# A change to a kernel

A Trainium2 kernel in Tile. Each change is traced through the code before it is run; then its result is given, and at the end why.

## The inputs

From the reference program:

~~~python
D_MODEL = 1024
BATCH = 1
SEQ = 256
DEPTH = 2
N_HEADS = 8
KV_HEADS = 2
GROUP = N_HEADS // KV_HEADS
HEAD_DIM = 64
Q_DIM = N_HEADS * HEAD_DIM
KV_DIM = KV_HEADS * HEAD_DIM
WINDOW = 128
BLOCK = 128
NUM_BUCKETS = 32
MAX_DISTANCE = 128
CONV_DIM = 512
CONV_WIDTH = 31
N_BRANCHES = 2
GATE_DIM = N_BRANCHES * D_MODEL
IN_DIM = Q_DIM + 2 * KV_DIM + 2 * CONV_DIM + GATE_DIM
D_FF = 2816
PLE_DIM = 256
NEG_INF = -1e9
kernel_name = "hybrid_gated_swa_conformer_encoder"
_drawn_inputs = setup_inputs
def setup_inputs(seed: int = 0) -> dict:
    key = jax.random.key(seed)
    ks = jax.random.split(key, 26)
    f32 = jnp.float32
    def w(k, shape, fan_in):
        return jax.random.normal(k, shape, f32) * (fan_in ** -0.5)
    def gain(k, shape):
        return 1.0 + 0.02 * jax.random.normal(k, shape, f32)
    L, D = DEPTH, D_MODEL
    return {
        "x": jax.random.normal(ks[0], (BATCH, SEQ, D), f32),
        "p": jax.random.normal(ks[1], (DEPTH, BATCH, SEQ, PLE_DIM), f32),
        "rel_bias": 0.1 * jax.random.normal(ks[2], (NUM_BUCKETS, N_HEADS), f32),
        "norm_ffn1": gain(ks[3], (L, D)),
        "w_ffn1_in": w(ks[4], (L, D, 2 * D_FF), D),
        "w_ffn1_out": w(ks[5], (L, D_FF, D), D_FF),
        "norm_mix": gain(ks[6], (L, D)),
        "w_in": w(ks[7], (L, D, IN_DIM), D),
        "q_norm": gain(ks[8], (L, HEAD_DIM)),
        "k_norm": gain(ks[9], (L, HEAD_DIM)),
        "sink": 0.5 * jax.random.normal(ks[10], (L, N_HEADS), f32),
        "conv_w": w(ks[11], (L, CONV_WIDTH, CONV_DIM), CONV_WIDTH),
        "conv_b": 0.02 * jax.random.normal(ks[12], (L, CONV_DIM), f32),
        "conv_ln_g": gain(ks[13], (L, CONV_DIM)),
        "conv_ln_b": 0.02 * jax.random.normal(ks[14], (L, CONV_DIM), f32),
        "w_attn_out": w(ks[15], (L, Q_DIM, D), Q_DIM),
        "w_conv_out": w(ks[16], (L, CONV_DIM, D), CONV_DIM),
        "w_o": w(ks[17], (L, D, D), D),
        "norm_ffn2": gain(ks[18], (L, D)),
        "w_ffn2_in": w(ks[19], (L, D, 2 * D_FF), D),
        "w_ffn2_out": w(ks[20], (L, D_FF, D), D_FF),
        "norm_pe": gain(ks[21], (L, D)),
        "w_pe_gate": w(ks[22], (L, D, D), D),
        "w_pe_proj": w(ks[23], (L, PLE_DIM, D), PLE_DIM),
    }
def setup_inputs(seed=0):
    import zlib
    import numpy as np
    out = dict(_drawn_inputs(seed))
    spreads = {}
    factors = {'rel_bias': 8.0,
     'norm_ffn1': 5.686,
     'norm_mix': 6.101,
     'q_norm': 8.0,
     'k_norm': 8.0,
     'sink': 8.0,
     'conv_b': 14.215,
     'conv_ln_g': 18.909,
     'conv_ln_b': 24.563,
     'norm_ffn2': 6.232,
     'norm_pe': 64.0}
    for name, (base, spread) in spreads.items():
        noise = np.random.default_rng([zlib.crc32(name.encode()), seed]).standard_normal(out[name].shape)
        drawn = base * np.exp(spread * noise) if base else spread * noise
        out[name] = __import__('jax').numpy.asarray(drawn.astype(out[name].dtype))
    for name, factor in factors.items():
        out[name] = (out[name] * factor).astype(out[name].dtype)
    return out
~~~

## The kernel

This version passes the check below.

~~~python
import math
from contextlib import ExitStack
import concourse.bass as bass
import concourse.tile as tile
from concourse import mybir
from concourse.masks import make_identity
from concourse._compat import with_exitstack
F32 = mybir.dt.float32
F32R = mybir.dt.float32r
AF = mybir.ActivationFunctionType
ALU = mybir.AluOpType
AX = mybir.AxisListType
P = 128
T = 256
D = 1024
KD = D // P
L = 2
FF = 2816
KF = FF // P
HD = 64
QD = 512
CD = 512
KC = CD // P
TAPS = 31
PAD = TAPS // 2
GROUP = 4
NH = 8
PLE = 256
NREL = 512
NEG = -1e9
LOOK = 6
RAW_BUFS = 4
BACKGROUND = 800
WEIGHTS_LAG = 100
ATTN = 7
W_BUFS = 7
class Weights:
    def __init__(self, tc, raw_pool, w_pool):
        self.tc, self.nc = tc, tc.nc
        self.raw_pool, self.w_pool = raw_pool, w_pool
        self.units, self.specs = [], []
        self.raw, self.ready, self.held, self.hooks = {}, {}, {}, []
        self.next_load = self.next_prep = self.next_get = 0
        self.rest, self.pin, self.lag = 0, None, 0
    def unit(self, k, n, sources):
        self.units.append((k, n, sources))
        return len(self.units) - 1
    def spec(self, k, n, pieces):
        self.specs.append((k, n, pieces, False))
    def raw_spec(self, unit, k, c0, n):
        self.specs.append((k, n, [(unit, 0, c0, 0, n)], True))
    def limit(self):
        held = [p[0] for s in self.specs[self.next_get : self.next_prep] if s[3] for p in s[2]]
        return min(held) + RAW_BUFS - 1 if held else len(self.units) - 1
    def load_upto(self, u):
        while self.next_load <= min(u, self.limit(), len(self.units) - 1):
            k, n, sources = self.units[self.next_load]
            t = self.raw_pool.tile([P, KD * 256], F32, name="raw", tag="raw")
            v = t[:, : k * n].rearrange("p (k n) -> p k n", n=n)
            for place, src in sources:
                self.nc.sync.dma_start(place(v), src)
            self.raw[self.next_load] = v
            self.next_load += 1
    def prep_upto(self, i):
        nc = self.nc
        while self.next_prep <= min(i, len(self.specs) - 1):
            k, n, pieces, as_is = self.specs[self.next_prep]
            for u, *_ in pieces:
                self.load_upto(u + RAW_BUFS - 2)
                if u >= self.next_load:
                    return
            if as_is:
                ((u, k0, s0, _, w),) = pieces
                self.ready[self.next_prep] = self.raw[u][:, k0 : k0 + k, s0 : s0 + w]
                self.next_prep += 1
                continue
            hi = self.w_pool.tile([P, KD * P], F32R, name="w_hi")
            lo = self.w_pool.tile([P, KD * P], F32R, name="w_lo")
            hv = hi[:, : k * n].rearrange("p (k n) -> p k n", n=n)
            lv = lo[:, : k * n].rearrange("p (k n) -> p k n", n=n)
            for u, k0, s0, d0, w in pieces:
                src = self.raw[u][:, k0 : k0 + k, s0 : s0 + w]
                parts = (
                    nc.scalar.copy(out=hv[:, :, d0 : d0 + w], in_=src),
                    nc.vector.tensor_tensor(
                        out=lv[:, :, d0 : d0 + w],
                        in0=src,
                        in1=hv[:, :, d0 : d0 + w].bitcast(F32),
                        op=ALU.subtract,
                    ),
                )
                if self.pin:
                    for ins in parts:
                        self.pin(ins)
                    self.pin = None
            self.ready[self.next_prep] = (hv, lv)
            self.next_prep += 1
    def later(self, n, fn):
        self.hooks.append((self.next_get + n - 1, fn))
    def finish(self):
        for _, fn in self.hooks:
            fn()
        self.hooks = []
    def get(self):
        i = self.next_get
        due = [fn for at, fn in self.hooks if at <= i]
        self.hooks = [h for h in self.hooks if h[0] > i]
        for fn in due:
            fn()
        p0 = self.tc.cur_priority
        self.tc.cur_priority = p0 + self.lag
        self.prep_upto(i + LOOK - self.rest)
        self.tc.cur_priority = p0
        self.next_get += 1
        return self.ready.pop(i)
@with_exitstack
def encoder_kernel(ctx: ExitStack, tc: tile.TileContext, a: dict, out: bass.AP):
    nc = tc.nc
    PS = bass.MemoryType.PSUM
    const = ctx.enter_context(tc.tile_pool(name="const", bufs=1))
    raw_pool = ctx.enter_context(tc.tile_pool(name="raw_pool", bufs=RAW_BUFS))
    w_pool = ctx.enter_context(tc.tile_pool(name="w_pool", bufs=W_BUFS))
    gap0 = ctx.enter_context(tc.tile_pool(name="gap0", bufs=1))
    xp = ctx.enter_context(tc.tile_pool(name="xp", bufs=1))
    tmp = ctx.enter_context(tc.tile_pool(name="tmp", bufs=2))
    gap1 = ctx.enter_context(tc.tile_pool(name="gap1", bufs=1))
    for gap in (gap0, gap1):
        nc.gpsimd.memset(gap.tile([P, 16], F32, name="gap"), 0.0)
    dram = ctx.enter_context(tc.tile_pool(name="dram", bufs=1, space=bass.MemoryType.DRAM))
    mmp = ctx.enter_context(tc.tile_pool(name="mmp", bufs=4, space=PS))
    atp = ctx.enter_context(tc.tile_pool(name="atp", bufs=2, space=PS))
    def mm_tile(name):
        return mmp.tile([P, 512], F32, name=name, tag="mm")
    def at_tile(name):
        return atp.tile([P, 1024], F32, name=name, tag="at")
    ident = const.tile([P, P], F32, name="ident")
    make_identity(nc, ident)
    x_ld = raw_pool.tile([P, 2, D], F32, name="x_ld", tag="raw")
    xv = a["x"][0].rearrange("(t p) d -> p t d", p=P)
    for i in range(4):
        s = slice(i * 256, (i + 1) * 256)
        nc.sync.dma_start(x_ld[:, :, s], xv[:, :, s])
    col = {}
    par = const.tile([P, 96], F32, name="par")
    def load_params(tile_, rows, load):
        r0 = 0
        for name in rows:
            if name in ("q_norm", "k_norm"):
                for hf in range(2):
                    load(tile_[r0 : r0 + L, hf * HD : (hf + 1) * HD], a[name])
                r0 += L
                continue
            n = a[name].shape[1] // P
            load(tile_[r0 : r0 + L * n, :], a[name].rearrange("l (k p) -> (l k) p", p=P))
            r0 += L * n
    def place_params(tile_, rows, c0):
        r0 = 0
        for name in rows:
            n = 1 if name in ("q_norm", "k_norm") else a[name].shape[1] // P
            col[name] = (c0 + r0, n)
            r0 += L * n
        ps = at_tile("ps_par")
        nc.tensor.transpose(ps[:, :r0], tile_[:r0, :], ident[:r0, :r0])
        nc.scalar.copy(out=par[:, c0 : c0 + r0], in_=ps[:, :r0])
        return c0 + r0
    rows_first = const.tile([L * KD, P], F32, name="rows_first")
    load_params(rows_first, ("norm_ffn1",), nc.scalar.dma_start)
    ws = Weights(tc, raw_pool, w_pool)
    def whole(v):
        return v
    def cols_unit(w, k, c0, n):
        return ws.unit(k, n, [(whole, w[: k * P, c0 : c0 + n].rearrange("(k p) n -> p k n", p=P))])
    def ffn_specs(w_in, w_out, quick=False):
        for j in range(KF // 2):
            if quick and j == 0:
                for c in range(2):
                    for c0 in (0, FF):
                        u = cols_unit(w_in, KD, c0 + c * P, P)
                        ws.spec(KD, P, [(u, 0, 0, 0, P)])
                continue
            ug = cols_unit(w_in, KD, j * 256, 256)
            uu = cols_unit(w_in, KD, FF + j * 256, 256)
            for c in range(2):
                ws.spec(KD, P, [(ug, 0, c * P, 0, P)])
                ws.spec(KD, P, [(uu, 0, c * P, 0, P)])
        for f in range(KD // 2):
            us = [
                ws.unit(n, 256, [(whole, w_out[k0 * P : (k0 + n) * P, f * 256 : (f + 1) * 256].rearrange("(k p) n -> p k n", p=P))])
                for k0, n in KGROUPS
            ]
            for c in range(2):
                for u, (_, n) in zip(us, KGROUPS):
                    ws.spec(n, P, [(u, 0, c * P, 0, P)])
    KGROUPS = [(0, 8), (8, 7), (15, 7)]
    def mix_specs(l):
        w = a["w_in"][l]
        c0 = QD + 2 * P
        def conv_specs(j, n):
            uv = cols_unit(w, KD, c0 + j * P, n * P)
            ug = cols_unit(w, KD, c0 + CD + j * P, n * P)
            for c in range(n):
                ws.spec(KD, P, [(uv, 0, c * P, 0, P)])
                ws.spec(KD, P, [(ug, 0, c * P, 0, P)])
        conv_specs(0, 2)
        ukv = cols_unit(w, KD, QD, 256)
        for i in range(2):
            ws.spec(KC, 256, [(ukv, i * KC, 0, 0, 256)])
        for i in range(2):
            uq = cols_unit(w[i * KC * P : (i + 1) * KC * P], KC, 0, QD)
            for k in range(0, KC, 2):
                ws.spec(2, QD, [(uq, k, 0, 0, QD)])
        conv_specs(2, 2)
        g0 = QD + 2 * P + 2 * CD
        for j in range(8):
            u = cols_unit(w, KD, g0 + j * 256, 256)
            for c in range(2):
                ws.spec(KD, P, [(u, 0, c * P, 0, P)])
        w = a["w_attn_out"][l]
        for j in range(2):
            src = w[:, j * 512 : (j + 1) * 512].rearrange("(v c p) n -> v p c n", v=2, p=HD)
            u = ws.unit(KC, 512, [
                (lambda v: v[0:HD], src[0]),
                (lambda v: v[HD : 2 * HD], src[1]),
            ])
            for c in range(2):
                ws.raw_spec(u, KC, c * 256, 256)
        w = a["w_conv_out"][l]
        for j in range(2):
            u = cols_unit(w, KC, j * 512, 512)
            for c in range(2):
                ws.raw_spec(u, KC, c * 256, 256)
        w = a["w_o"][l]
        for j in range(4):
            u = cols_unit(w, KD, j * 256, 256)
            for c in range(2):
                ws.spec(KD, P, [(u, 0, c * P, 0, P)])
    def pe_specs(l):
        up = cols_unit(a["w_pe_proj"][l], 2, 0, 1024)
        for c in range(2):
            ws.spec(2, 512, [(up, 0, c * 512, 0, 512)])
        for j in range(4):
            u = cols_unit(a["w_pe_gate"][l], KD, j * 256, 256)
            for c in range(2):
                ws.spec(KD, P, [(u, 0, c * P, 0, P)])
    for l in range(L):
        ffn_specs(a["w_ffn1_in"][l], a["w_ffn1_out"][l], quick=l == 0)
        mix_specs(l)
        ffn_specs(a["w_ffn2_in"][l], a["w_ffn2_out"][l])
        pe_specs(l)
    ones_d = const.tile([P, P], F32, name="ones_d")
    nc.gpsimd.memset(ones_d, 1.0 / D)
    eps6 = const.tile([P, 1], F32, name="eps6")
    nc.gpsimd.memset(eps6, 1e-6)
    eps5 = const.tile([P, 1], F32, name="eps5")
    nc.gpsimd.memset(eps5, 1e-5)
    def pcol(name, l, k):
        c0, n = col[name]
        return par[:, c0 + l * n + k : c0 + l * n + k + 1]
    def mm3(ps, w, x, first=True, last=True, k0=0, x_k0=0, n_k=None, cols=slice(0, P)):
        (wh, wl), (xh, xl) = w, x
        n_k = wh.shape[1] if n_k is None else n_k
        for k in range(n_k):
            kx = x_k0 + k
            f, e = first and k == 0, last and k == n_k - 1
            nc.tensor.matmul(ps, wh[:, k0 + k, cols], xh[:, kx, :], start=f, stop=False)
            nc.tensor.matmul(ps, wh[:, k0 + k, cols], xl[:, kx, :], start=False, stop=False)
            nc.tensor.matmul(ps, wl[:, k0 + k, cols], xh[:, kx, :], start=False, stop=e)
    def pair(name, x, fresh):
        if not fresh:
            ps = mm_tile(name).rearrange("p (c t) -> p c t", c=2)
            return ps, [lambda c=c: mm3(ps[:, c, :], ws.get(), x) for c in range(2)]
        ps = at_tile(name).rearrange("p (c t) -> p c t", c=2)[:, :, :T]
        w = []
        def start(c):
            w.append(ws.get())
            mm3(ps[:, c, :], w[c], x, last=False, n_k=KD - 1)
        def end():
            start(1)
            for c in range(2):
                mm3(ps[:, c, :], w[c], x, first=False, k0=KD - 1, x_k0=KD - 1, n_k=1)
        return ps, [lambda: start(0), end]
    x32 = xp.tile([P, KD, T], F32, name="x32", tag="x32")
    def new_x(tag, name):
        return (
            xp.tile([P, KD, T], F32R, name=name + "h", tag=tag + "h"),
            xp.tile([P, KD, T], F32R, name=name + "l", tag=tag + "l"),
        )
    pending = []
    def flush():
        while pending and gate.ready:
            pending.pop(0)()
    def flush_urgent():
        with tc.high_priority(offset=300):
            flush()
    def group(products, evac):
        for i, fn in enumerate(products):
            fn()
            if i == 0:
                flush()
        pending.append(evac)
    def rsqrt_of(ps, eps, name, **kw):
        sd = tmp.tile([P, T], F32, name="sd", bufs=1)
        nc.scalar.activation(out=sd, in_=ps, func=AF.Sqrt, bias=eps)
        r = tmp.tile([P, T], F32, name=name, **kw)
        nc.vector.reciprocal(out=r, in_=sd)
        return r
    def newton(r, v, n):
        t = tmp.tile([P, n], F32, name="nwt", tag=f"nwt{n}")
        nc.gpsimd.tensor_tensor(out=t, in0=r, in1=r, op=ALU.mult)
        nc.gpsimd.tensor_tensor(out=t, in0=t, in1=v, op=ALU.mult)
        nc.gpsimd.tensor_scalar(out=t, in0=t, scalar1=-0.5, scalar2=1.5, op0=ALU.mult, op1=ALU.add)
        nc.gpsimd.tensor_tensor(out=r, in0=r, in1=t, op=ALU.mult)
    def table(func):
        tc.keep_in_program_order(nc.scalar.preload_act_table(func))
    class gate:
        ready = True
    class Stat:
        def __init__(self):
            self.acc = None
        def add(self, src):
            if self.acc is None:
                self.acc = tmp.tile([P, T], F32, name="sq_acc", bufs=1)
                nc.scalar.activation(out=self.acc, in_=src, func=AF.Square)
                return
            sq = tmp.tile([P, T], F32, name="sq")
            nc.scalar.activation(out=sq, in_=src, func=AF.Square)
            nc.gpsimd.tensor_tensor(out=self.acc, in0=self.acc, in1=sq, op=ALU.add)
        def finish(self, after, tokens=False):
            gate.ready = False
            ws.later(after, lambda: self.done(tokens))
            return self
        def done(self, tokens):
            ps = mm_tile("ps_stat")
            nc.tensor.matmul(ps[:, :T], ones_d, self.acc, start=True, stop=True)
            if tokens:
                for t in range(2):
                    nc.tensor.matmul(
                        ps[:, T + 2 * t : T + 2 * t + 2], self.acc[:, t * P : (t + 1) * P], ones_d[:, 0:2],
                        start=True, stop=True,
                    )
            gate.ready = True
            self.r = rsqrt_of(ps[:, :T], eps6, "r_x", bufs=1)
            if tokens:
                m = ps[:, T : T + 4]
                sd = tmp.tile([P, 4], F32, name="sd_tok")
                nc.scalar.activation(out=sd, in_=m, func=AF.Sqrt, bias=eps6)
                self.r_tok = tmp.tile([P, 4], F32, name="r_tok")
                nc.vector.reciprocal(out=self.r_tok, in_=sd)
                self.eps_tok = tmp.tile([P, 4], F32, name="eps_tok")
                nc.vector.tensor_scalar(
                    out=self.eps_tok, in0=m, scalar1=1e-6, scalar2=1e-6, op0=ALU.add, op1=ALU.mult
                )
    def emit_x(k, gain, xn, stat):
        src = x32[:, k, :]
        nc.scalar.activation(out=xn[0][:, k, :], in_=src, func=AF.Copy, scale=gain)
        nc.vector.scalar_tensor_tensor(
            out=xn[1][:, k, :], in0=src, scalar=gain, in1=xn[0][:, k, :].bitcast(F32),
            op0=ALU.mult, op1=ALU.subtract,
        )
        stat.add(src)
    def bcast(r, n):
        return r.unsqueeze(1).broadcast_to([P, n, T])
    def split(dst, src, c=None):
        hi, lo = dst
        nc.scalar.copy(out=hi, in_=src)
        nc.vector.tensor_tensor(out=lo, in0=src, in1=hi.bitcast(F32), op=ALU.subtract)
    x_cur = new_x("xa", "x0")
    stat = Stat()
    with tc.manual_schedule(engines={mybir.EngineType.Activation, mybir.EngineType.DVE}):
        n_par = place_params(rows_first, ("norm_ffn1",), 0)
        xT = {}
        def keep_x(k):
            copy = nc.scalar.copy if k % 2 else nc.vector.tensor_copy
            copy(out=x32[:, k, :], in_=xT[k])
        for k in range(KD):
            xT[k] = (mm_tile if 2 <= k < 6 else at_tile)("ps_xt")[:, :T]
            for t in range(2):
                nc.tensor.transpose(xT[k][:, t * P : (t + 1) * P], x_ld[:, t, k * P : (k + 1) * P], ident)
            gain = pcol("norm_ffn1", 0, k)
            xh, xl = (x[:, k, :] for x in x_cur)
            nc.scalar.activation(out=xh, in_=xT[k], func=AF.Copy, scale=gain)
            nc.vector.scalar_tensor_tensor(
                out=xl, in0=xT[k], scalar=gain, in1=xh.bitcast(F32), op0=ALU.mult, op1=ALU.subtract
            )
            if k >= 2:
                keep_x(k - 2)
        ws.prep_upto(0)
        keep_x(KD - 2)
        keep_x(KD - 1)
        ws.prep_upto(1)
        for k in range(KD):
            stat.add(x32[:, k, :])
    r_cur = stat.finish(5)
    late = {}
    rows_late = ("norm_mix", "norm_ffn2", "norm_pe", "conv_b", "conv_ln_g", "conv_ln_b", "q_norm", "k_norm")
    def late_loads(hp):
        def load(dst, src):
            tc.keep_in_program_order(nc.sync.dma_start(dst, src))
        rows = hp.tile([80, P], F32, name="rows_late")
        load_params(rows, rows_late, load)
        cw_ld = hp.tile([TAPS * KC, L, P], F32, name="cw_ld")
        for l in range(L):
            load(cw_ld[:, l, :], a["conv_w"][l].rearrange("t (c p) -> (t c) p", p=P))
        onehot = hp.tile([33, NREL], F32, name="onehot")
        load(onehot, a["onehot"])
        rb = const.tile([33, NH], F32, name="rb")
        nc.gpsimd.memset(rb[32:33, :], NEG)
        load(rb[0:32, :], a["rel_bias"])
        sink = const.tile([P, L * NH], F32, name="sink")
        load(sink, a["sink"].rearrange("l h -> (l h)").partition_broadcast(P))
        late["sink"] = sink
        late["ld"] = rows, cw_ld, onehot, rb
    def late_params():
        place_params(late["ld"][0], rows_late, n_par)
    def late_tables(hp):
        rows, cw_ld, onehot, rb = late.pop("ld")
        cw = const.tile([P, L, TAPS, KC], F32, name="cw")
        for l in range(L):
            ps = at_tile("ps_cw")
            nc.tensor.transpose(ps[:, : TAPS * KC], cw_ld[:, l, :], ident[: TAPS * KC, : TAPS * KC])
            nc.scalar.copy(out=cw[:, l].rearrange("p t c -> p (t c)"), in_=ps[:, : TAPS * KC])
        late["cw"] = cw
        kg = const.tile([P, L], F32, name="kg")
        cq, ck = col["q_norm"][0], col["k_norm"][0]
        nc.vector.scalar_tensor_tensor(
            out=kg, in0=par[:, cq : cq + L], scalar=HD ** -0.5, in1=par[:, ck : ck + L], op0=ALU.mult, op1=ALU.mult
        )
        late["kg"] = kg
        ps = at_tile("ps_rb")
        nc.tensor.matmul(ps[:NH, :NREL], rb, onehot, start=True, stop=True)
        tb = hp.tile([NH, NREL], F32, name="tb")
        nc.vector.tensor_copy(tb, ps[:NH, :NREL])
        late["tb"] = tb
    def late_write():
        tb_d = dram.tile([NH, NREL], F32, name="tb_d")
        tc.keep_in_program_order(nc.sync.dma_start(tb_d, late.pop("tb")))
        late["tb_d"] = tb_d
    def late_bias():
        bias = const.tile([P, NH, 3 * P], F32, name="bias")
        base = late.pop("tb_d")[:, :]
        skew = bass.AP(base.tensor, base.offset, [[1, P], [NREL, NH], [1, 3 * P]])
        tc.keep_in_program_order(nc.sync.dma_start(bias, skew))
        late["bias"] = bias
    def ffn(hp, l, x_in, stat_in, gain_name, xn, stat, hooks):
        h = (
            hp.tile([P, KF, T], F32R, name="h_hi"),
            hp.tile([P, KF, T], F32R, name="h_lo"),
        )
        def gate_up(j):
            ps, products = pair("ps_gu", x_in, j == 0)
            def evac():
                gu = tmp.tile([P, 2, T], F32, name="gu")
                nc.vector.tensor_tensor(
                    out=gu, in0=ps, in1=bcast(stat_in.r, 2), op=ALU.mult
                )
                sg = tmp.tile([P, T], F32, name="sg")
                nc.scalar.activation(out=sg, in_=gu[:, 0, :], func=AF.Silu)
                hh = tmp.tile([P, T], F32, name="hh")
                nc.vector.tensor_tensor(out=hh, in0=sg, in1=gu[:, 1, :], op=ALU.mult)
                split((h[0][:, j, :], h[1][:, j, :]), hh)
            group(products, evac)
        def down(f):
            ps = mm_tile("ps_fo")
            def evac():
                nc.vector.scalar_tensor_tensor(
                    out=x32[:, f, :], in0=ps[:, :T], scalar=0.5, in1=x32[:, f, :], op0=ALU.mult, op1=ALU.add
                )
                emit_x(f, pcol(gain_name, l, f), xn, stat)
            group(
                [
                    lambda i=i, k0=k0: mm3(ps[:, :T], ws.get(), h, first=i == 0, last=i == 2, x_k0=k0)
                    for i, (k0, n) in enumerate(KGROUPS)
                ],
                evac,
            )
        for j in range(KF):
            if j in hooks:
                hooks[j]()
            gate_up(j)
        for f in range(KD):
            down(f)
        flush_urgent()
    def mix(l, u, st, xn, stat):
        cw, kg, bias, sink = (late[n] for n in ("cw", "kg", "bias", "sink"))
        with tc.tile_pool(name="mix_pool", bufs=1) as mp:
            nc.gpsimd.memset(mp.tile([P, 8], F32, name="gap"), 0.0)
            cpad = mp.tile([P, KC, T + 2 * PAD], F32, name="cpad", tag="cpad")
            nc.gpsimd.memset(cpad[:, :, 0:PAD], 0.0)
            nc.gpsimd.memset(cpad[:, :, PAD + T :], 0.0)
            y = mp.tile([P, KC, T], F32, name="y")
            background = tc.cur_priority + BACKGROUND
            ws.lag = WEIGHTS_LAG
            def tap(i, t):
                src = cpad[:, i, t : t + T]
                w = cw[:, l, t, i : i + 1]
                if t == 0:
                    nc.vector.tensor_scalar(
                        out=y[:, i, :], in0=src, scalar1=w, scalar2=pcol("conv_b", l, i), op0=ALU.mult, op1=ALU.add
                    )
                else:
                    nc.vector.scalar_tensor_tensor(
                        out=y[:, i, :], in0=src, scalar=w, in1=y[:, i, :], op0=ALU.mult, op1=ALU.add
                    )
            def conv_in(i):
                ps, products = pair("ps_c", u, i == 0)
                def evac():
                    cc = tmp.tile([P, 2, T], F32, name="gu")
                    nc.vector.tensor_tensor(
                        out=cc, in0=ps, in1=bcast(st.r, 2), op=ALU.mult
                    )
                    sg = tmp.tile([P, T], F32, name="sg")
                    nc.scalar.activation(out=sg, in_=cc[:, 1, :], func=AF.Sigmoid)
                    nc.vector.tensor_tensor(out=cpad[:, i, PAD : PAD + T], in0=sg, in1=cc[:, 0, :], op=ALU.mult)
                    p0 = tc.cur_priority
                    for t in range(TAPS):
                        tc.cur_priority = background + KC * t + i
                        tap(i, t)
                    tc.cur_priority = p0
                group(products, evac)
            for i in range(2):
                conv_in(i)
            vt = mp.tile([P, 2, P], F32, name="vt")
            kn = mp.tile([P, 2, P], F32, name="kn")
            kT = mp.tile([P, T], F32, name="kT")
            def head_norms(ps, heads):
                n = 2 * heads
                ms = tmp.tile([P, n], F32, name="ms", tag=f"ms{n}", bufs=1)
                r = tmp.tile([P, n], F32, name="rh", tag=f"rh{n}", bufs=1)
                for t in range(2):
                    for h in range(heads):
                        junk = tmp.tile([P, HD], F32, name="junk")
                        nc.scalar.activation(
                            out=junk, in_=ps[:, t, h * HD : (h + 1) * HD], func=AF.Square, scale=HD ** -0.5,
                            accum_out=ms[:, t * heads + h : t * heads + h + 1],
                        )
                for t in range(2):
                    s = slice(t * heads, (t + 1) * heads)
                    nc.gpsimd.tensor_scalar(
                        out=ms[:, s], in0=ms[:, s], scalar1=st.eps_tok[:, 2 * t : 2 * t + 1], scalar2=None, op0=ALU.add
                    )
                nc.scalar.activation(out=r, in_=ms, func=AF.Sqrt)
                nc.vector.reciprocal(out=r, in_=r)
                newton(r, ms, n)
                return r
            def keys_values():
                ps = at_tile("ps_kv").rearrange("p (t n) -> p t n", t=2)
                def half(i):
                    wh, wl = ws.get()
                    for t in range(2):
                        ts = slice(t * P, (t + 1) * P)
                        for k in range(KC):
                            kx = i * KC + k
                            o_ = ps[:, t, 0 : 2 * P]
                            nc.tensor.matmul(o_, u[0][:, kx, ts], wh[:, k, :], start=kx == 0, stop=False)
                            nc.tensor.matmul(o_, u[0][:, kx, ts], wl[:, k, :], start=False, stop=False)
                            nc.tensor.matmul(o_, u[1][:, kx, ts], wh[:, k, :], start=False, stop=kx == KD - 1)
                def evac():
                    for t in range(2):
                        nc.scalar.activation(
                            out=vt[:, t, :], in_=ps[:, t, P : 2 * P], func=AF.Copy,
                            scale=st.r_tok[:, 2 * t : 2 * t + 1],
                        )
                    rk = head_norms(ps, 2)
                    for t in range(2):
                        for h in range(2):
                            s = slice(h * HD, (h + 1) * HD)
                            nc.scalar.activation(
                                out=kn[:, t, s], in_=ps[:, t, s], func=AF.Copy,
                                scale=rk[:, 2 * t + h : 2 * t + h + 1],
                            )
                    ws.later(5, turn)
                def turn():
                    pt = mm_tile("ps_kt")
                    for t in range(2):
                        nc.tensor.transpose(pt[:, t * P : (t + 1) * P], kn[:, t, :], ident)
                    nc.scalar.activation(out=kT, in_=pt[:, :T], func=AF.Copy, scale=kg[:, l : l + 1])
                group([lambda i=i: half(i) for i in range(2)], evac)
            keys_values()
            qn = mp.tile([P, 2, GROUP, 2, HD], F32, name="qn", tag="sqq")
            qT = mp.tile([P, GROUP, T], F32, name="qT")
            def queries():
                ps = at_tile("ps_q").rearrange("p (t n) -> p t n", t=2)
                def part(i):
                    wh, wl = ws.get()
                    for t in range(2):
                        ts = slice(t * P, (t + 1) * P)
                        for k in range(2):
                            kx = 2 * i + k
                            o_ = ps[:, t, :]
                            nc.tensor.matmul(o_, u[0][:, kx, ts], wh[:, k, :], start=kx == 0, stop=False)
                            nc.tensor.matmul(o_, u[0][:, kx, ts], wl[:, k, :], start=False, stop=False)
                            nc.tensor.matmul(o_, u[1][:, kx, ts], wh[:, k, :], start=False, stop=kx == KD - 1)
                def evac():
                    rq = head_norms(ps, NH)
                    for t in range(2):
                        for h in range(NH):
                            nc.scalar.activation(
                                out=qn[:, t, h % GROUP, h // GROUP, :], in_=ps[:, t, h * HD : (h + 1) * HD],
                                func=AF.Copy, scale=rq[:, t * NH + h : t * NH + h + 1],
                            )
                    ws.later(4, turn)
                def turn():
                    pt = at_tile("ps_qt").rearrange("p (c t) -> p c t", c=GROUP)
                    for c in range(GROUP):
                        for t in range(2):
                            nc.tensor.transpose(
                                pt[:, c, t * P : (t + 1) * P], qn[:, t, c].rearrange("p v d -> p (v d)"), ident
                            )
                    for c in range(0, GROUP, 2):
                        nc.scalar.copy(
                            out=qT[:, c : c + 2, :].rearrange("p c (t q) -> p (c t) q", q=P),
                            in_=pt[:, c : c + 2, :].rearrange("p c (t q) -> p (c t) q", q=P)[:, :, ::-1],
                        )
                group([lambda i=i: part(i) for i in range(4)], evac)
            queries()
            o = mp.tile([P, GROUP, T], F32, name="o")
            sc = {}
            o_ps = {}
            def scores(qb, v):
                ps = at_tile("ps_s").rearrange("p (c k) -> p c k", c=GROUP)
                s = mp.tile([P, GROUP, T], F32, name="s", tag="s", bufs=2)
                for c in range(GROUP):
                    nc.tensor.matmul(
                        ps[:, c, :],
                        qT[v * HD : (v + 1) * HD, c, qb * P : (qb + 1) * P],
                        kT[v * HD : (v + 1) * HD, :],
                        start=True, stop=True,
                    )
                off = P - qb * P
                nm = tmp.tile([P, GROUP], F32, name="nm")
                for c in range(GROUP):
                    hd = l * NH + v * GROUP + c
                    nc.vector.tensor_tensor_reduce(
                        out=s[:, c, :], in0=ps[:, c, :], in1=bias[:, v * GROUP + c, off : off + T],
                        scale=1.0, scalar=sink[:, hd : hd + 1], op0=ALU.add, op1=ALU.max,
                        accum_out=nm[:, c : c + 1],
                    )
                nc.gpsimd.tensor_scalar(out=nm, in0=nm, scalar1=-1.0, scalar2=None, op0=ALU.mult)
                den = tmp.tile([P, GROUP], F32, name="den")
                for c in range(GROUP):
                    nc.scalar.activation(
                        out=s[:, c, :], in_=s[:, c, :], func=AF.Exp, bias=nm[:, c : c + 1],
                        accum_out=den[:, c : c + 1],
                    )
                hs = slice(l * NH + v * GROUP, l * NH + (v + 1) * GROUP)
                es = tmp.tile([P, GROUP], F32, name="es")
                nc.gpsimd.tensor_tensor(out=es, in0=nm, in1=sink[:, hs], op=ALU.add)
                nc.scalar.activation(out=es, in_=es, func=AF.Exp)
                nc.gpsimd.tensor_tensor(out=den, in0=den, in1=es, op=ALU.add)
                nc.vector.reciprocal(out=den, in_=den)
                for c in range(GROUP):
                    nc.scalar.activation(out=s[:, c, :], in_=s[:, c, :], func=AF.Copy, scale=den[:, c : c + 1])
                sc[qb, v] = s
            def attend(qb, v):
                s = sc.pop((qb, v))
                ps = at_tile("ps_pt").rearrange("p (b c q) -> p b c q", b=2, c=GROUP)
                for b in range(2):
                    for c in range(GROUP):
                        nc.tensor.transpose(ps[:, b, c, :], s[:, c, b * P : (b + 1) * P], ident)
                pT = mp.tile([P, 2, GROUP * P], F32, name="pTs", tag="pTs", bufs=2)
                nc.scalar.copy(out=pT, in_=ps.rearrange("p b c q -> p b (c q)"))
                sc[qb, v] = pT
            def gather(qb, v):
                pT = sc.pop((qb, v))
                if v == 0:
                    o_ps[qb] = mm_tile("ps_o")
                for b in range(2):
                    nc.tensor.matmul(
                        o_ps[qb][v * HD : (v + 1) * HD, :],
                        vt[:, b, v * HD : (v + 1) * HD], pT[:, b, :],
                        start=b == 0, stop=b == 1,
                    )
                if v == 1:
                    ov = o_ps.pop(qb).rearrange("p (c q) -> p c q", c=GROUP)
                    nc.scalar.copy(out=o[:, :, qb * P : (qb + 1) * P], in_=ov[:, :, ::-1])
            for at, fn in (
                (0, lambda: scores(0, 0)), (1, lambda: scores(0, 1)),
                (3, lambda: attend(0, 0)), (4, lambda: scores(1, 0)), (5, lambda: attend(0, 1)),
                (5, lambda: gather(0, 0)), (6, lambda: scores(1, 1)), (7, lambda: gather(0, 1)),
                (8, lambda: attend(1, 0)), (10, lambda: attend(1, 1)), (10, lambda: gather(1, 0)),
                (12, lambda: gather(1, 1)),
            ):
                ws.later(at + ATTN, fn)
            for i in range(2, KC):
                conv_in(i)
            g = mp.tile([P, 2 * KD, T], F32, name="g")
            def gates(i):
                ps, products = pair("ps_g", u, False)
                def evac():
                    nc.vector.tensor_tensor(out=g[:, i : i + 2, :], in0=ps, in1=bcast(st.r, 2), op=ALU.mult)
                group(products, evac)
            def squash(i):
                gs = g[:, i : i + 4, :]
                tc.keep_in_program_order(nc.scalar.activation(out=gs, in_=gs, func=AF.Sigmoid))
            for i in range(0, 2 * KD, 2):
                gates(i)
                if i == 12:
                    for k in (0, 4, 8):
                        squash(k)
            def products(ps, x):
                w = ws.get()
                for c in range(2):
                    for k in range(KC):
                        nc.tensor.matmul(
                            ps[:, c * T : (c + 1) * T], w[:, k, c * P : (c + 1) * P], x[:, k, :],
                            start=k == 0, stop=k == KC - 1,
                        )
            def attn_out(f):
                ps = mm_tile("ps_ao")
                def evac():
                    gs = g[:, f : f + 2, :]
                    nc.vector.tensor_tensor(out=gs, in0=ps.rearrange("p (c t) -> p c t", c=2), in1=gs, op=ALU.mult)
                group([lambda: products(ps, o)], evac)
            yn = mp.tile([P, 2, CD], F32, name="yn", tag="sqq")
            def ln_by_token():
                mv = tmp.tile([P, 2, 2], F32, name="mv")
                ps = []
                for t in range(2):
                    ps.append(mm_tile("ps_yt"))
                    for i in range(KC):
                        nc.tensor.transpose(ps[t][:, i * P : (i + 1) * P], y[:, i, t * P : (t + 1) * P], ident)
                    six = tmp.tile([P, 6], F32, name="six")
                    nc.vector.bn_stats(out=six, in_=ps[t])
                    nc.vector.bn_aggr(out=mv[:, t, :], in_=six)
                rs = tmp.tile([P, 2], F32, name="rs")
                nc.scalar.activation(out=rs, in_=mv[:, :, 1], func=AF.Sqrt, bias=eps5)
                nc.vector.reciprocal(out=rs, in_=rs)
                table(AF.Silu)
                for t in range(2):
                    nc.vector.tensor_scalar(
                        out=yn[:, t, :], in0=ps[t], scalar1=mv[:, t, 0:1], scalar2=rs[:, t : t + 1],
                        op0=ALU.subtract, op1=ALU.mult,
                    )
            def ln_by_channel():
                for i in range(0, KC, 2):
                    ps = mm_tile("ps_yc").rearrange("p (f t) -> p f t", f=2)
                    for f in range(2):
                        for t in range(2):
                            nc.tensor.transpose(
                                ps[:, f, t * P : (t + 1) * P], yn[:, t, (i + f) * P : (i + f + 1) * P], ident
                            )
                    for f in range(2):
                        nc.scalar.activation(
                            out=y[:, i + f, :], in_=ps[:, f, :], func=AF.Silu,
                            scale=pcol("conv_ln_g", l, i + f), bias=pcol("conv_ln_b", l, i + f),
                        )
            for i in range(KC):
                if i == 1:
                    ln_by_token()
                if i == 3:
                    ln_by_channel()
                attn_out(2 * i)
                if i == 0:
                    squash(12)
            ym = [
                (
                    mp.tile([P, KC, T], F32R, name=f"ym_h{i}", tag="s", bufs=2),
                    mp.tile([P, KC, T], F32R, name=f"ym_l{i}", tag="pTs", bufs=2),
                )
                for i in range(2)
            ]
            def conv_out(f):
                ps = mm_tile("ps_co")
                def evac():
                    gs = g[:, KD + f : KD + f + 2, :]
                    nc.vector.tensor_tensor(out=gs, in0=ps.rearrange("p (c t) -> p c t", c=2), in1=gs, op=ALU.mult)
                    nc.vector.tensor_tensor(out=gs, in0=gs, in1=g[:, f : f + 2, :], op=ALU.add)
                    yh, yl = ym[f // KC]
                    split((yh[:, f % KC : f % KC + 2, :], yl[:, f % KC : f % KC + 2, :]), gs)
                group([lambda: products(ps, y)], evac)
            for f in range(0, KD, 2):
                conv_out(f)
            flush()
            def mix_out(f, n):
                ps = at_tile("ps_wo").rearrange("p (c t) -> p c t", c=2)[:, :, :T] if n == 2 else None
                ps = [mm_tile("ps_wo")[:, :T]] if n == 1 else [ps[:, c, :] for c in range(2)]
                def evac():
                    for c in range(n):
                        k = f + c
                        nc.vector.tensor_tensor(out=x32[:, k, :], in0=ps[c], in1=x32[:, k, :], op=ALU.add)
                        emit_x(k, pcol("norm_ffn2", l, k), xn, stat)
                def some(c, w, k0, k1):
                    for i in range(2):
                        a0, a1 = max(k0, i * KC), min(k1, (i + 1) * KC)
                        if a0 < a1:
                            mm3(ps[c], w, ym[i], first=a0 == 0, last=a1 == KD, k0=a0, x_k0=a0 - i * KC, n_k=a1 - a0)
                def all_():
                    if n == 1:
                        return some(0, ws.get(), 0, KD)
                    w = []
                    for c in range(2):
                        w.append(ws.get())
                        some(c, w[c], 0, KD - 2)
                    for c in range(2):
                        some(c, w[c], KD - 2, KD)
                group([all_], evac)
            ws.lag = 0
            mix_out(0, 2)
            for f in range(2, KD):
                mix_out(f, 1)
            flush_urgent()
    def embed(l, x_in, st, xn, stat):
        pw = [ws.get(), ws.get()]
        pl = late["pT"]
        pe = [None, None]
        def project(i):
            pe[i] = at_tile("ps_pp").rearrange("p (f t) -> p f t", t=T)
            for f in range(4):
                mm3(pe[i][:, f, :], pw[i], pl, cols=slice(f * P, (f + 1) * P))
        def one(f):
            ps = mm_tile("ps_pe")
            def evac():
                sg = tmp.tile([P, T], F32, name="sg")
                nc.vector.tensor_tensor(out=sg, in0=ps[:, :T], in1=st.r, op=ALU.mult)
                nc.scalar.activation(out=sg, in_=sg, func=AF.Sigmoid)
                hh = tmp.tile([P, T], F32, name="hh")
                nc.vector.tensor_tensor(out=hh, in0=pe[f // 4][:, f % 4, :], in1=sg, op=ALU.mult)
                nc.vector.tensor_tensor(out=x32[:, f, :], in0=hh, in1=x32[:, f, :], op=ALU.add)
                if xn is not None:
                    emit_x(f, pcol("norm_ffn1", l + 1, f), xn, stat)
                elif f < KD - 1:
                    ws.later(2, lambda: put(f))
            group([lambda: mm3(ps[:, :T], ws.get(), x_in)], evac)
        def put(f):
            po = mm_tile("ps_out")
            for t in range(2):
                nc.tensor.transpose(po[:, t * P : (t + 1) * P], x32[:, f, t * P : (t + 1) * P], ident)
            ot = tmp.tile([P, 2, P], F32, name="ot", tag="hh")
            nc.scalar.copy(out=ot, in_=po[:, :T].rearrange("p (t q) -> p t q", t=2))
            nc.sync.dma_start(out[0].rearrange("(t p) d -> p t d", p=P)[:, :, f * P : (f + 1) * P], ot)
        project(0)
        for f in range(KD):
            if f == 3:
                project(1)
            ws.rest = 1 if f == KD - 1 else 0
            one(f)
        flush_urgent()
        ws.rest, ws.pin = 0, tc.keep_in_program_order
        if xn is None:
            ws.finish()
            put(KD - 1)
    def embed_load(l):
        p_ld = tmp.tile([P, 2, PLE], F32, name="p_ld", tag="gu")
        tc.keep_in_program_order(nc.sync.dma_start(p_ld, a["p"][l, 0].rearrange("(t p) e -> p t e", p=P)))
        late["p_ld"] = p_ld
    def embed_input(hp):
        p_ld = late.pop("p_ld")
        pT = (hp.tile([P, 2, T], F32R, name="pT_h"), hp.tile([P, 2, T], F32R, name="pT_l"))
        ps = mm_tile("ps_pt")
        for e in range(2):
            for t in range(2):
                nc.tensor.transpose(
                    ps[:, e * T + t * P : e * T + (t + 1) * P], p_ld[:, t, e * P : (e + 1) * P], ident
                )
        split(pT, ps.rearrange("p (e t) -> p e t", e=2))
        late["pT"] = pT
    st = r_cur
    for l in range(L):
        with tc.tile_pool(name="ffn1_pool", bufs=1) as hp:
            hooks = {1: lambda: late_loads(hp), 5: late_params, 6: lambda: late_tables(hp), 8: late_write, 12: late_bias} if l == 0 else {}
            xn, stat = new_x("xa", f"xm{l}"), Stat()
            ffn(hp, l, x_cur, st, "norm_mix", xn, stat, hooks)
        x_cur, st = xn, stat.finish(3, tokens=True)
        xn, stat = new_x("xa", f"xf{l}"), Stat()
        mix(l, x_cur, st, xn, stat)
        x_cur, st = xn, stat.finish(3)
        with tc.tile_pool(name="ffn2_pool", bufs=1) as hp:
            xe = (hp.tile([P, KD, T], F32R, name="xe_h"), hp.tile([P, KD, T], F32R, name="xe_l"))
            stat = Stat()
            ffn(hp, l, x_cur, st, "norm_pe", xe, stat, {0: lambda: embed_load(l), 4: lambda: embed_input(hp)})
            x_cur, st = xe, stat.finish(4)
            xn, stat = (new_x("xa", f"xn{l}") if l + 1 < L else None), Stat()
            embed(l, x_cur, st, xn, stat)
            x_cur, st = xn, stat.finish(3)
def rel_onehot():
    import numpy as np
    rel = np.arange(NREL) - 255
    n = np.abs(rel)
    nf = np.maximum(n, 1).astype(np.float32)
    large = 8 + (np.log(nf / np.float32(8)) / np.float32(math.log(16)) * np.float32(8)).astype(np.int32)
    bucket = np.where(rel > 0, 16, 0) + np.where(n < 8, n, np.minimum(large, 15))
    m = np.zeros((33, NREL), np.float32)
    m[np.where(n <= 128, bucket, 32), np.arange(NREL)] = 1.0
    return m
_INS = [
    "x", "p", "rel_bias", "norm_ffn1", "w_ffn1_in", "w_ffn1_out", "norm_mix", "w_in", "q_norm", "k_norm",
    "sink", "conv_w", "conv_b", "conv_ln_g", "conv_ln_b", "w_attn_out", "w_conv_out", "w_o",
    "norm_ffn2", "w_ffn2_in", "w_ffn2_out", "norm_pe", "w_pe_gate", "w_pe_proj",
]
def kernel(**inputs):
    import numpy as np
    import concourse.bacc as bacc
    from concourse.bass_utils import run_bass_kernel_spmd as run
    nc = bacc.Bacc("TRN2", target_bir_lowering=False, num_devices=1)
    arrays, args = {}, {}
    for name in _INS + ["onehot"]:
        v = rel_onehot() if name == "onehot" else np.ascontiguousarray(inputs[name])
        arrays[f"in_{name}_dram"] = v
        args[name] = nc.dram_tensor(f"in_{name}_dram", v.shape, mybir.dt.from_np(v.dtype), kind="ExternalInput").ap()
    out = nc.dram_tensor("out_0_dram", (1, T, D), F32, kind="ExternalOutput").ap()
    with tile.TileContext(nc, schedule_with_timeline_sim=True) as tc:
        encoder_kernel(tc, args, out)
    r = run(nc, [arrays], core_ids=[0])
    return r.results[0]["out_0_dram"]
~~~

## The check

Each version is built for the chip and then run in the instruction-level simulator with its race detector on. The run must end, and the outputs must be finite and agree with the reference within bounds. A version can fail by a data race, a semaphore race, a deadlock, NaN or inf, wrong values, a read of memory that it has not written, or a refusal by the build. The simulator fills memory that was never written with NaN and refuses most reads of bytes that still belong to an earlier tile. Tile gives a tile its slot at its first write; tiles of one tag take their slots in the order in which the code first writes them, while other ready work may be reordered; a deadlock over slots is found when the kernel is built. The race detector takes semaphore waits and drains, with what follows from them, as order. Queue order serves between TensorE's matmuls and transposes, except in the row-tile case below; on another engine it does not order a compute instruction's write after an earlier compute instruction's read, whatever the distance. It also counts as data races, when nothing orders them, two engines on one PSUM bank and 32-partition quadrant, reads included; two matmuls from different row tiles of one tiling mode into one bank and quadrant; and two Pool instructions in which different Q7 cores both read or both write the same 16 partitions, the cores being counted from each operand's start partition. A wait on an engine's compute instruction covers its earlier compute instructions. Most reads of SBUF or PSUM bytes last written under another tensor's name are refused, padding included.

## Change 1, to the kernel above

~~~diff
--- before.py
+++ after.py
@@ -32,7 +32,7 @@
 RAW_BUFS = 4
 BACKGROUND = 800
 WEIGHTS_LAG = 100
-ATTN = 7
+ATTN = 6
 W_BUFS = 7
 class Weights:
     def __init__(self, tc, raw_pool, w_pool):
@@ -211,10 +211,12 @@
                 ws.spec(2, QD, [(uq, k, 0, 0, QD)])
         conv_specs(2, 2)
         g0 = QD + 2 * P + 2 * CD
-        for j in range(8):
-            u = cols_unit(w, KD, g0 + j * 256, 256)
+        def gate_specs(j):
+            u = cols_unit(a["w_in"][l], KD, g0 + j * 256, 256)
             for c in range(2):
                 ws.spec(KD, P, [(u, 0, c * P, 0, P)])
+        for j in range(7):
+            gate_specs(j)
         w = a["w_attn_out"][l]
         for j in range(2):
             src = w[:, j * 512 : (j + 1) * 512].rearrange("(v c p) n -> v p c n", v=2, p=HD)
@@ -224,6 +226,7 @@
             ])
             for c in range(2):
                 ws.raw_spec(u, KC, c * 256, 256)
+        gate_specs(7)
         w = a["w_conv_out"][l]
         for j in range(2):
             u = cols_unit(w, KC, j * 512, 512)
@@ -678,7 +681,7 @@
                 (3, lambda: attend(0, 0)), (4, lambda: scores(1, 0)), (5, lambda: attend(0, 1)),
                 (5, lambda: gather(0, 0)), (6, lambda: scores(1, 1)), (7, lambda: gather(0, 1)),
                 (8, lambda: attend(1, 0)), (10, lambda: attend(1, 1)), (10, lambda: gather(1, 0)),
-                (12, lambda: gather(1, 1)),
+                (11, lambda: gather(1, 1)),
             ):
                 ws.later(at + ATTN, fn)
             for i in range(2, KC):
@@ -692,7 +695,7 @@
             def squash(i):
                 gs = g[:, i : i + 4, :]
                 tc.keep_in_program_order(nc.scalar.activation(out=gs, in_=gs, func=AF.Sigmoid))
-            for i in range(0, 2 * KD, 2):
+            for i in range(0, 2 * KD - 2, 2):
                 gates(i)
                 if i == 12:
                     for k in (0, 4, 8):
@@ -745,13 +748,10 @@
                             scale=pcol("conv_ln_g", l, i + f), bias=pcol("conv_ln_b", l, i + f),
                         )
             for i in range(KC):
-                if i == 1:
-                    ln_by_token()
-                if i == 3:
-                    ln_by_channel()
                 attn_out(2 * i)
-                if i == 0:
-                    squash(12)
+            ln_by_token()
+            gates(2 * KD - 2)
+            ln_by_channel()
             ym = [
                 (
                     mp.tile([P, KC, T], F32R, name=f"ym_h{i}", tag="s", bufs=2),
@@ -770,6 +770,8 @@
                 group([lambda: products(ps, y)], evac)
             for f in range(0, KD, 2):
                 conv_out(f)
+                if f == 0:
+                    squash(12)
             flush()
             def mix_out(f, n):
                 ps = at_tile("ps_wo").rearrange("p (c t) -> p c t", c=2)[:, :, :T] if n == 2 else None
~~~

### Trace

Step 1. The diff, hunk by hunk.
- `ATTN` 7 → 6: every attention hook fires one `get` earlier.
- `mix_specs`: gate units go through `gate_specs(j)`, reading `a["w_in"][l]`. Seven are declared before `w_attn_out`.
- `gate_specs(7)` lies between the attn_out and conv_out specs. Raw units are renumbered, on tags `raw`, `w_hi`, `w_lo`.
- `gather(1, 1)` offset 12 → 11: last write of `o`, tags `pTs` and `mm`.
- The gates loop stops at i=12.
- The attn_out loop loses both LN calls and `squash(12)`; then `ln_by_token()`, `gates(14)`, `ln_by_channel()`. This touches `y`, `yn`, `g[14:16]` and `mm` banks.
- `squash(12)` follows the `conv_out(0)` group: `g[12:16]`.

Step 2. Is each `get` matched with its spec? Let N be the first spec of `conv_specs(2, 2)`. Specs: N..N+3 conv, N+4..N+17 gates 0-6, N+18..N+21 attn_out raw, N+22,23 gate 7, N+24..N+27 conv_out raw, N+28..N+35 w_o. Gets: `conv_in(2)` and `conv_in(3)` take 4, `gates(0..12)` 14, attn_out 4, `gates(14)` 2, conv_out 4, mix_out 8. They agree. `gates(14)` unpacks an (hi, lo) tuple and receives one, and `products` receives raw views. Gate 7 covers columns g0+1792 to g0+2047, which are `g[14:16]`. `w` is rebound to `w_attn_out` by then, but `gate_specs` names `a["w_in"][l]` itself, so the columns are right.

Step 3. Can a raw slot be overwritten while a raw view is still to be read, or does prep return early and leave `ready.pop(i)` without a key? Call the attn_out units U and U+1, gate 7 U+2, conv_out U+3 and U+4, w_o U+5..U+8. There are four slots.
- get N+12 preps N+18 (U) and loads through U+2, over U-2, which was already prepared.
- get N+14 preps N+20 (U+1); the limit is U+3. That slot held U-1, whose specs N+16,17 were prepared earlier.
- get N+16 preps N+22 from loaded U+2; get N+18 preps N+24 from loaded U+3.
- get N+20: `next_get` is N+20, held minimum U+1, limit U+4. N+26 needs U+4, which may be loaded over U. The matmuls of N+18 and N+19 are already in the code above that load, so U's slot waits for them.
- get N+22: held minimum U+3, limit U+6. N+28 needs U+5; U+1 was last read at N+21, and U+2's two specs were split at gets N+16 and N+17.
- get N+26: held minimum U+4, limit U+7. N+32 needs U+7; U+3's reads at N+24,25 have been written.
- get N+28 holds nothing; N+34 needs U+8, and U+4 was read at N+26,27.
No early return leaves a missing key, and no view is overwritten.

Step 4. The `w_hi`/`w_lo` slots: seven of each. `prep_upto(i + 6)` covers seven specs at most, four of them raw in this stretch, so fewer slots are live than among plain gate specs. The two-weight hold in `mix_out(0, 2)` is unchanged.

Step 5. Does `ATTN = 6` let scores precede `qT` or `kT`? The queries evac runs in the flush after get N, where `next_get` is N+1, so its `ws.later(4, turn)` fires at N+4. The keys evac runs after the first query get (N-4); its `later(5)` fires at N+1. Hooks at offset `at + 6` fire at N+at+5, so `scores(0,0)` comes at N+5. One get of margin remains, and `qT` is written first.

Step 6. The attention tail. `attend(1,0)` at N+13, `attend(1,1)` then `gather(1,0)` at N+15, `gather(1,1)` at N+16. `sc[1,1]` has become `pT` at N+15, before it is popped. `o` is first read after get N+18, so both query blocks are present. The two `s` slots: (1,0) at N+9 follows `attend(0,0)` at N+8, and (1,1) at N+11 follows `attend(0,1)` at N+10. The two `pTs` slots: (1,0) at N+13 follows `gather(0,0)` at N+10, and (1,1) at N+15 follows `gather(0,1)` at N+12. `o_ps[1]` lives for about one get.

Step 7. `g` by column. Inside the loop at i=12, `squash(8)` reads `g[8:12]`; `gates(10)` was evacuated in the flush of `gates(12)`. The evac of `gates(12)` runs in `attn_out(0)`. `attn_out` evacs multiply `g[0:8]`, squashed before. Is `g[14:16]` written before `squash(12)`? `gates(14)` appends its evac after its own flush, and `conv_out(0)` flushes it after its first product. `squash(12)` comes next in the code, so it reads written columns. The first consumer of `g[12:14]` is the `conv_out(4)` evac, flushed in `conv_out(6)`; `g[14:16]` is used later still. Each column gets Sigmoid once and before its product.

Step 8. LN order. `ln_by_token` transposes `y` into two mm tiles and writes both halves of `yn`; `ln_by_channel` reads `yn` and writes `y`; `conv_out(0)` reads `y` after that. All taps of `y` were written in the evacs of `conv_in`, the last of them flushed in `gates(0)`. Their later priority does not remove the data dependency. `yn` shares tag `sqq` with `qn`, whose last reads were in `turn` at N+4.

Step 9. Can the four mm slots lock? First writes run ao6, yt0, yt1, ps_g, yc0, yc1, co0. At ps_g the live tiles are ao6, yt0, yt1; ao4's evac was flushed in `attn_out(6)`, so a slot comes free. yt0 and yt1 are released by `tensor_scalar` operations that need no later mm tile. ao6's evac needs only DVE and `g[6:8]`. At co0 the others are ps_g, yc0, yc1: three, with the fourth slot for co0. The ps_g evac needs only `ps` and `st.r`. Of these holders only yt0 waits on a later tile, yt1, through `rs`, and yt1 finds a slot while ao6 and yt0 are held, so no cycle appears.

Step 10. Activation tables. `squash(12)` now comes after `table(AF.Silu)` and the Silu activations. The Trainium skill's ScalarE page says a pass of the compiler back end places a load before every activation that needs one; the cost is a switch. Even if being kept in order puts `squash(12)` behind Silu, Silu depends on `y` and `yn`, and neither of those depends on `g`. No circular wait forms.

Step 11. New operands: none. The same instructions run in the same shapes, and pool sizes are unchanged. The evac of `gates(14)` reads PSUM on DVE as before. Pool instructions are not reordered among themselves except with the attention hooks, where their data goes through tracked tiles.

Step 12. Weighing. No fault was met. The riskiest accesses are `squash(12)` on `g[14:16]`, closed by the flush inside `conv_out(0)`'s `group`, and the raw slots, closed by `return min(held) + RAW_BUFS - 1`. The arithmetic stays the same. The forecast is that the version passes; what remains is uncertainty about the scheduler.

Verdict before the run: it passes the check (chance of passing: 92 in 100).

### Result

The version passed the check. It also gave the right result on a Trainium2 chip.

## Why change 1 passed

A near version read memory that it had not written, or went out of bounds:

~~~text
RuntimeError: Attempt to read data for sbuf tensor o_2830 (id: 355) accessed memory that's potentially conflicting with
  - h_hi_208 (line 450, id: 36)
~~~

From that version to this one:

~~~diff
--- before.py
+++ after.py
@@ -33,5 +33,5 @@
 BACKGROUND = 800
 WEIGHTS_LAG = 100
-ATTN = 7
+ATTN = 6
 W_BUFS = 7
 class Weights:
@@ -216,5 +216,5 @@
             for c in range(2):
                 ws.spec(KD, P, [(u, 0, c * P, 0, P)])
-        for j in range(6):
+        for j in range(7):
             gate_specs(j)
         w = a["w_attn_out"][l]
@@ -227,5 +227,4 @@
             for c in range(2):
                 ws.raw_spec(u, KC, c * 256, 256)
-        gate_specs(6)
         gate_specs(7)
         w = a["w_conv_out"][l]
@@ -683,5 +682,5 @@
                 (5, lambda: gather(0, 0)), (6, lambda: scores(1, 1)), (7, lambda: gather(0, 1)),
                 (8, lambda: attend(1, 0)), (10, lambda: attend(1, 1)), (10, lambda: gather(1, 0)),
-                (12, lambda: gather(1, 1)),
+                (11, lambda: gather(1, 1)),
             ):
                 ws.later(at + ATTN, fn)
@@ -697,8 +696,9 @@
                 gs = g[:, i : i + 4, :]
                 tc.keep_in_program_order(nc.scalar.activation(out=gs, in_=gs, func=AF.Sigmoid))
-            for i in range(0, 2 * KD - 4, 2):
+            for i in range(0, 2 * KD - 2, 2):
                 gates(i)
-            for k in (0, 4):
-                squash(k)
+                if i == 12:
+                    for k in (0, 4, 8):
+                        squash(k)
             def products(ps, x):
                 w = ws.get()
@@ -750,11 +750,7 @@
             for i in range(KC):
                 attn_out(2 * i)
-                if i == 0:
-                    squash(8)
             ln_by_token()
-            gates(2 * KD - 4)
+            gates(2 * KD - 2)
             ln_by_channel()
-            gates(2 * KD - 2)
-            squash(12)
             ym = [
                 (
@@ -775,4 +771,6 @@
             for f in range(0, KD, 2):
                 conv_out(f)
+                if f == 0:
+                    squash(12)
             flush()
             def mix_out(f, n):
~~~

The change takes products out from between the attention tail and `attn_out`. The easiest break is therefore reading `o` before its second query block exists.

Let N be the first get of `conv_in(2)`. A hook registered by `ws.later(n, fn)` when `next_get` is N fires at get N + n − 1. Four conv gets and seven gate pairs put the first `attn_out` get at N+18. `ATTN = 6` with `(11, lambda: gather(1, 1))` gives n = 17, so the copy into `o` is issued at N+16, before `group([lambda: products(ps, o)], evac)` reads it. Tile can then order that read after the write.

The near version kept 7 and 12, so n = 19 and the gather fires at N+18. Its loop `range(0, 2 * KD - 4, 2)` has only six gate pairs, which puts the first `attn_out` get at N+16. Two `attn_out` products read all of `o` while the block for `qb` = 1 is unwritten. Those bytes likely still belong to `h_hi` of the closed FFN pool, and the message names `o_2830` against `h_hi_208`. The message does not name the reading instruction.

The deciding rule comes from the code, where hooks are counted in gets, and from the message: for most reads, a tile's bytes must be written under its own name before they are read.

The trace in hindsight. Step 6 decided it: `gather(1,1)` at N+16 against the first read of `o` after get N+18. The recount agrees, and steps 2, 3 and 5 recount correctly too.

Step 4 is false in "four of them raw in this stretch". The window N+18..N+24 holds five raw specs (N+18 to N+21 and N+24). The conclusion stands, since fewer `w_hi`/`w_lo` tiles are then live.

Step 10 rests on how `keep_in_program_order` acts, which is not printed. Step 12 ranks `squash(12)` and the raw slots as riskiest and leaves out `o`, where the near version broke. The pass settles the slot doubt of step 9 and the scheduler doubt of step 12 for this build.

To carry over. When products are moved across work scheduled by a count of gets, recount the get at which each hook fires against the first get whose matmuls read its output, here `gather(1, 1)` against the first `attn_out`.
